# A change to a kernel

A Trainium2 kernel in Tile. Each change is traced through the code before it is run; then its result is given, and at the end why.

## The inputs

From the reference program:

~~~python
D_MODEL = 1024
BATCH = 1
SEQ = 2048
DEPTH = 1
CHUNK = 64
RWKV_HEADS = 16
RWKV_HEAD_DIM = 64
RWKV_WIDTH = RWKV_HEADS * RWKV_HEAD_DIM
DECAY_LORA = 64
ICLR_LORA = 64
S5_GROUPS = 32
S5_GROUP_DIM = 16
S5_WIDTH = S5_GROUPS * S5_GROUP_DIM
S5_STATE = 64
SHIFT_WIDTH = 3 * RWKV_WIDTH + DECAY_LORA + ICLR_LORA
IN_WIDTH = SHIFT_WIDTH + RWKV_WIDTH + 2 * S5_WIDTH + 2 * D_MODEL
SPLIT_POINTS = (SHIFT_WIDTH,
                SHIFT_WIDTH + RWKV_WIDTH,
                SHIFT_WIDTH + RWKV_WIDTH + S5_WIDTH,
                SHIFT_WIDTH + RWKV_WIDTH + 2 * S5_WIDTH,
                SHIFT_WIDTH + RWKV_WIDTH + 2 * S5_WIDTH + D_MODEL)
RWKV_SPLITS = (RWKV_WIDTH, 2 * RWKV_WIDTH, 3 * RWKV_WIDTH, 3 * RWKV_WIDTH + DECAY_LORA)
RMS_EPS = 1e-6
LNX_EPS = 64e-5
DT_MIN = 1e-3
DT_MAX = 1e-1
kernel_name = 'rwkv7_s5_gated_hybrid_block'
_first_inputs = setup_inputs
_narrow_inputs = setup_inputs
~~~

The reference program's inputs, by name, type and shape:

~~~text
x: float32 [1, 2048, 1024]
norm_g: float32 [1, 1024]
w_in: float32 [1, 1024, 7296]
mu_shift: float32 [1, 3200]
w0: float32 [1, 1024]
w_up: float32 [1, 64, 1024]
a0: float32 [1, 1024]
a_up: float32 [1, 64, 1024]
k_k: float32 [1, 1024]
k_a: float32 [1, 1024]
r_k: float32 [1, 16, 64]
lnx_g: float32 [1, 1024]
lnx_b: float32 [1, 1024]
lam_re: float32 [1, 32, 64]
lam_im: float32 [1, 32, 64]
log_dt: float32 [1, 32]
b_re: float32 [1, 32, 64, 16]
b_im: float32 [1, 32, 64, 16]
c_re: float32 [1, 32, 16, 64]
c_im: float32 [1, 32, 16, 64]
d_skip: float32 [1, 32, 16]
w_glu: float32 [1, 512, 1024]
b_glu: float32 [1, 1024]
p_a: float32 [1, 1024, 1024]
p_b: float32 [1, 512, 1024]
w_out: float32 [1, 1024, 1024]
final_g: float32 [1024]
~~~

## The kernel

This version passes the check below. Parts that the changes do not touch are left out, as marked.

~~~python
import math
from itertools import chain
from contextlib import ExitStack
import concourse.bass as bass
import concourse.tile as tile
from concourse import mybir
from concourse._compat import with_exitstack
from concourse.masks import make_identity
F32 = mybir.dt.float32
F32R = mybir.dt.float32r
AF = mybir.ActivationFunctionType
ALU = mybir.AluOpType
PSUM = bass.MemoryType.PSUM
DRAM = bass.MemoryType.DRAM
P = 128
T = 2048
D = 1024
NP = 8
TB = 512
NTB = T // TB
# ... lines 21 to 23 left out
GB = 4
# ... lines 25 to 99 left out
):
    nc = tc.nc
    pe, act, pool, sp = nc.tensor, nc.scalar, nc.gpsimd, nc.sync
# ... lines 103 to 106 left out
    w_in, w_glu, p_a, p_b, w_out = w_in[0], w_glu[0], p_a[0], p_b[0], w_out[0]
    const = ctx.enter_context(tc.tile_pool(name="const", bufs=1))
    wp = ctx.enter_context(tc.tile_pool(name="wp", bufs=2))
    psg = ctx.enter_context(tc.tile_pool(name="psg", bufs=2, space=PSUM))
    psm = ctx.enter_context(tc.tile_pool(name="psm", bufs=3, space=PSUM))
# ... lines 112 to 116 left out
    sb_d = [dtile(f"sb_d{i}", [D, TB]) for i in range(NTB)]
    ga_d = [dtile(f"ga_d{i}", [D, TB]) for i in range(NTB)]
    gb_d = [dtile(f"gb_d{i}", [512, TB]) for i in range(NTB)]
    pa_d = [dtile(f"pa_d{i}", [D, TB]) for i in range(NTB)]
# ... lines 121 to 127 left out
    ones = wp.tile([P, 4, P], F32, tag="raw", name="ones")[:, 0, :]
# ... lines 129 to 154 left out
        sp.dma_start(out=nrows, in_=norm_g[0].rearrange("(n p) -> n p", p=P))
        yield
        o = 0
        for src, n in ((mu_shift, 25), (w0, 8), (a0, 8), (k_k, 8), (k_a, 8), (r_k, 8), (lnx_g, 8), (lnx_b, 8), (d_skip, 4), (b_glu, 8)):
# ... lines 159 to 186 left out
    def dma_w(src, nk, name, alt=False):
        raws = []
        for a in range(0, nk, 4):
            if a and alt:
                raw = hp.tile([P, 4, P], F32, tag="xa", name=f"raw_{name}_{a}")
            else:
                raw = wp.tile([P, 4, P], F32, tag="raw", name=f"raw_{name}_{a}")
# ... lines 194 to 196 left out
    rest_ = []
    def split_later(hi, lo, src):
        act.copy(hi, src)
        rest_.append(lambda: dve.tensor_tensor(out=lo, in0=src, in1=hi.bitcast(F32), op=ALU.subtract))
    def split_w(raw, name, later=False):
        hi = wp.tile([P, 4, P], F32R, tag="whi", bufs=3, name=f"whi_{name}")
        lo = wp.tile([P, 4, P], F32R, tag="wlo", bufs=3, name=f"wlo_{name}")
        (split_later if later else split)(hi, lo, raw)
        return hi, lo
    def load_w(src, nk, name):
        return [split_w(raw, f"{name}_{i}") for i, raw in enumerate(dma_w(src, nk, name))]
    def gemm_g(ps, w, xs, nk, n=2):
        xhi, xlo = xs
        for k in range(nk):
            hi, lo = w[k // 4]
# ... lines 212 to 216 left out
    def gemm(ps, w, xs, nk):
        for _ in gemm_g(ps, w, xs, nk):
            pass
    def split(hi, lo, src, scale=None):
        if scale is None:
            act.copy(hi, src)
            dve.tensor_tensor(out=lo, in0=src, in1=hi.bitcast(F32), op=ALU.subtract)
        else:
            act.activation(out=hi, in_=src, func=AF.Copy, scale=scale)
            dve.scalar_tensor_tensor(out=lo, in0=src, scalar=scale, in1=hi.bitcast(F32), op0=ALU.mult, op1=ALU.subtract)
    phr = ctx.enter_context(ExitStack())
    hp = phr.enter_context(tc.tile_pool(name="hp", bufs=2, side="right"))
    phz = ctx.enter_context(ExitStack())
    zp = phz.enter_context(tc.tile_pool(name="zp", bufs=3, side="right"))
    gp = phz.enter_context(tc.tile_pool(name="gp", bufs=2, side="right"))
    ph1 = ExitStack()
    if True:
        one = ph1.enter_context(tc.tile_pool(name="one", bufs=1))
        phu = ExitStack()
        u1 = phu.enter_context(tc.tile_pool(name="u1", bufs=1, side="right"))
        sm = ph1.enter_context(tc.tile_pool(name="sm", bufs=3))
        pst = phu.enter_context(tc.tile_pool(name="pst", bufs=2, space=PSUM))
        pso = phu.enter_context(tc.tile_pool(name="pso", bufs=1, space=PSUM))
# ... lines 240 to 246 left out
        HS = (slice(0, 64), slice(64, 128))
        def drain(g):
            for _ in g:
                pass
# ... lines 251 to 260 left out
        H, XW, XA, Z, GT, U = {}, {}, {}, {}, {}, {}
# ... lines 262 to 264 left out
        def rstd(ss):
            dve.tensor_tensor(out=ss[:, 0:1], in0=ss[:, 0:1], in1=ss[:, 1:2], op=ALU.add)
            dve.tensor_scalar(out=ss[:, 0:1], in0=ss[:, 0:1], scalar1=1.0 / D, scalar2=1e-6, op0=ALU.mult, op1=ALU.add)
            pool.tensor_tensor(out=ss[:, 0:1], in0=ss[:, 0:1], in1=mhalf, op=ALU.pow)
        def turn(tb, j, q, xq):
# ... lines 270 to 273 left out
            for i in range(4):
                k = 4 * q + i
                hi, lo = hhi[:, k, j * P:(j + 1) * P], hlo[:, k, j * P:(j + 1) * P]
# ... lines 277 to 280 left out
        def phase_a_early(tb, first):
# ... lines 282 to 287 left out
            def front(j):
                ss = sss[j] = sm.tile([P, 2], F32, tag="ss", name=f"ss_{tb}_{j}")
# ... lines 290 to 305 left out
            for j in range(NJ):
                if j == 2:
                    first.split(1)
                    drain(par)
# ... lines 310 to 321 left out
        def load_x(tb, j, q):
            if tb < NTB and j < TB // P:
                t0 = tb * TB + j * P
# ... lines 325 to 330 left out
        SS = {}
        def square(tb, j, q):
# ... lines 333 to 335 left out
                SS[tb, j] = sm.tile([P, 2], F32, tag="ss", name=f"ss_{tb}_{j}")
            ss = SS[tb, j]
# ... lines 338 to 340 left out
        def phase_a_second(tb):
            new_h(tb)
            def front(j):
                if j < TB // P:
                    for q in range(2):
                        ss = square(tb, j, q)
                    rstd(ss)
                    return ss
            ss = front(0)
            yield
            for j in range(TB // P):
# ... lines 352 to 357 left out
                ss = front(j + 1)
                yield
        def phase_a_late(tb):
# ... lines 361 to 368 left out
            for j in range(TB // P):
                nxt = (tb, j + 1) if j + 1 < TB // P else (tb + 1 if tb > 1 else NTB, 0)
                ss = square(tb, j, 1)
# ... lines 372 to 381 left out
        def shift(ps, dst, ci):
            act.activation(out=dst, in_=ps, func=AF.Copy, scale=omm(ci))
            def rest():
                dve.scalar_tensor_tensor(out=dst[:, 1:TB], in0=ps[:, 0:TB - 1], scalar=mu(ci), in1=dst[:, 1:TB], op0=ALU.mult, op1=ALU.add)
                dve.scalar_tensor_tensor(out=dst[:, 0:1], in0=carry[:, ci:ci + 1], scalar=mu(ci), in1=dst[:, 0:1], op0=ALU.mult, op1=ALU.add)
                act.copy(carry[:, ci:ci + 1], ps[:, TB - 1:TB])
# ... lines 388 to 396 left out
        def settle():
            for _ in range(len(rest_)):
                rest_.pop(0)()
        class Job:
# ... lines 401 to 410 left out
            def split(self, i):
                self.dma()
                while len(self.w) <= i:
                    self.w.append(split_w(self.raws[len(self.w)], f"{self.name}_{len(self.w)}", True))
            def run(self):
# ... lines 416 to 418 left out
                for a in range(2):
                    self.split(a)
                    hi, lo = self.w[a]
# ... lines 422 to 442 left out
        def stream(js):
            js = list(js)
# ... lines 445 to 449 left out
            for i, j in enumerate(js):
                nxt = js[i + 1] if i + 1 < len(js) else None
# ... lines 452 to 478 left out
        def with_bg(js, g, gap, end=True):
# ... lines 480 to 489 left out
        def lora(tbs):
            def fin(tb, ps):
                zl = gp.tile([P, TB], F32, tag="sq", name=f"zl{tb}")
# ... lines 493 to 495 left out
                def more():
# ... lines 497 to 520 left out
        def extra(kind, i, tbs):
            c0 = base[kind] + i * P
            def fin(tb, ps):
                nm = f"{kind}{i}_{tb}"
                t = gp.tile([P, TB], F32, tag="sq", name="ex" + nm)
                if kind == "gb" or kind == "ga":
                    act.activation(out=t, in_=ps, func=AF.Tanh, scale=0.5)
                    def rest():
                        GA.add((kind, i, tb))
                        dve.scalar_tensor_tensor(out=t, in0=t, scalar=1.0, in1=ps, op0=ALU.add, op1=ALU.mult)
                        pool.dma_start(out=(gb_d if kind == "gb" else ga_d)[tb][i * P:(i + 1) * P, :], in_=t)
# ... lines 532 to 542 left out
        def load_ya(tb):
# ... lines 544 to 547 left out
            for k in range(9):
                while k < 8 and (k, tb) not in YA:
                    yield
                if k < 8:
                    raws.append(gp.tile([P, TB], F32, tag="xh", name=f"yraw{tb}_{k}"))
# ... lines 553 to 596 left out
        def prep1(p, tb):
# ... lines 598 to 605 left out
            th = u1.tile([P, TB], F32, tag="tha", name="tha" + n)
# ... lines 607 to 614 left out
            sq = gp.tile([P, TB], F32, tag="sq", name="sq" + n)
            kh = u1.tile([P, TB], F32, tag="kh", name="kh" + n)
            act.activation(out=kh, in_=th, func=AF.Identity, bias=col(49, p, pd), scale=col(41, p, pd))
            yield
            act.activation(out=sq, in_=k, func=AF.Square, scale=col(41, p))
            dve.tensor_tensor_scan(out=g, data0=smask.rearrange("p c t -> p (c t)"), data1=g, initial=0.0, op0=ALU.mult, op1=ALU.add)
            yield
            dve.scalar_tensor_tensor(out=th, in0=th, scalar=1.0, in1=k, op0=ALU.add, op1=ALU.mult)
# ... lines 623 to 625 left out
            act.activation(out=en, in_=g, func=AF.Exp, scale=-1.0)
            yield
            pss = psm.tile([P, TB], F32, tag="m", name="pss" + n)
            for c in range(NC // 2):
                pe.matmul(pss[:, 2 * c:2 * c + 2], sq[:, c * P:(c + 1) * P], onec, start=True, stop=True)
            dve.tensor_tensor(out=kh, in0=k, in1=kh, op=ALU.mult)
# ... lines 632 to 640 left out
            dve.tensor_tensor(out=bk[:, :, 1, :], in0=c3(kh), in1=c3(en), op=ALU.mult)
            dve.scalar_tensor_tensor(out=kh, in0=r, scalar=col(57, p), in1=kh, op0=ALU.mult, op1=ALU.mult)
            yield
            dve.scalar_tensor_tensor(out=bk[:, :, 0, :], in0=c3(th), scalar=col(41, p, pd2), in1=c3(en), op0=ALU.mult, op1=ALU.mult)
# ... lines 645 to 649 left out
            dve.scalar_tensor_tensor(out=ar[:, :, 1:C], in0=c3(k)[:, :, 1:C], scalar=col(49, p, pd2), in1=c3(eg)[:, :, 0:C - 1], op0=ALU.mult, op1=ALU.mult)
            dve.tensor_scalar(out=ar[:, :, 0:1], in0=c3(k)[:, :, 0:1], scalar1=col(49, p, pd2), scalar2=None, op0=ALU.mult)
            yield
            pool.tensor_tensor(out=ar[:, :, C:2 * C], in0=c3(r), in1=c3(eg), op=ALU.mult)
# ... lines 654 to 663 left out
        def post1b(p, tb):
            n = f"_{p}_{tb}"
            u = U[p, tb]
            sq = u1.tile([P, TB], F32, tag="ysq", name="ysq" + n)
            act.activation(out=sq, in_=u["y"], func=AF.Square)
            u["ysq"] = sq
            gt = GT[p, tb] = gp.tile([P, TB], F32, tag="gt", bufs=1, name="gt" + n)
            sp.dma_start(out=gt, in_=ga_d[tb][p * P:(p + 1) * P, :])
        def bcast2(dst, src):
            for h in range(2):
                sp.dma_start(out=dst[HS[h]], in_=src[h].partition_broadcast(64))
        def sums(a, b, i):
# ... lines 676 to 686 left out
            if b:
                sp.dma_start(out=sd[0:2, :], in_=rows[0:2, :])
            if a:
                sp.dma_start(out=sd[2:4, :], in_=rows[32:34, :])
            if b:
                cmp_ = sm.tile([P, 8], F32, tag="cmp", name=f"cmp{i}")
                sp.dma_start(out=cmp_, in_=sd[0:2].rearrange("r (a b) -> (r a) b", b=8))
# ... lines 694 to 697 left out
            if b:
                dve.tensor_scalar(out=cmp_, in0=cmp_, scalar1=1.0 / 64, scalar2=64e-5, op0=ALU.mult, op1=ALU.add)
                pool.tensor_tensor(out=cmp_, in0=cmp_, in1=mhalf.to_broadcast([P, 8]), op=ALU.pow)
                sp.dma_start(out=sd2.rearrange("r (a b) -> (r a) b", b=8), in_=cmp_)
# ... lines 702 to 704 left out
            if a:
                rkv_ = U[a]["rkv"] = rkb
                dve.tensor_tensor(out=rkv_, in0=rkb, in1=U[a]["v"], op=ALU.mult)
                DONE["v"] += 1
            yield
        def post2(p, tb):
            n = f"_{p}_{tb}"
            u = U.pop((p, tb))
            y = u["y"]
            dve.scalar_tensor_tensor(out=y, in0=y, scalar=col(65, p), in1=u["rs"], op0=ALU.mult, op1=ALU.mult)
            yield
            dve.scalar_tensor_tensor(out=y, in0=u["rkv"], scalar=col(73, p), in1=y, op0=ALU.add, op1=ALU.add)
            yield
            gt = GT.pop((p, tb))
            dve.scalar_tensor_tensor(out=gt, in0=y, scalar=0.5, in1=gt, op0=ALU.mult, op1=ALU.mult)
            sp.dma_start(out=ya_d[tb][p * P:(p + 1) * P, :], in_=gt)
            YA.add((p, tb))
            yield
        am = amask.rearrange("p a t -> p (a t)").unsqueeze(1)
        def prep2(p, tb):
# ... lines 725 to 729 left out
            for c2 in range(NC // 4):
# ... lines 731 to 735 left out
                cs_ = slice(4 * c2, 4 * c2 + 4)
                for h in (1, 0):
                    for i in range(4):
                        c = 4 * c2 + i
                        act.activation(out=at[HS[h], c, 0, h, :], in_=pas[h][HS[h], i, 0:C], func=AF.Copy, scale=dd[HS[h], c:c + 1])
                    h = 1 - h
                    o_ = HS[1 - h]
                    dve.tensor_tensor(out=at[o_, cs_, 0, h, :], in0=pas[h][o_, :, 0:C], in1=am[o_, :, 0:C].to_broadcast([C, 4, C]), op=ALU.mult)
                    dve.tensor_tensor(out=at[:, cs_, 1, h, :], in0=pas[h][:, :, C:2 * C], in1=am[:, :, C:2 * C].to_broadcast([P, 4, C]), op=ALU.mult)
                if c2 == 1:
                    for h in range(2):
                        for b in range(2):
                            s0 = 64 * h + 32 * b
                            sp.dma_start(out=ld[h, b].rearrange("c s t -> s c t"), in_=at[s0:s0 + 32, :, 0, h, 32 * b:32 * b + 32])
# ... lines 750 to 752 left out
            for q in range(4):
                sp.dma_start(out=ix[32 * q:32 * q + 32], in_=ldf)
            bt = up.tile([P, NC, 2, C], F32, tag="BT", name="BT" + n)
            for c2 in range(NC // 4):
                pb = psm.tile([P, 4, P], F32, tag="m", name=f"pb{n}_{c2}")
                cs_ = slice(4 * c2, 4 * c2 + 4)
                for i in range(4):
                    pe.transpose(pb[:, i, :], bk[:, 4 * c2 + i, 0:2, :].rearrange("p a s -> p (a s)"), ident)
                act.copy(bt[:, cs_, 0, :], pb[:, :, 0:C])
                for h in range(2):
                    act.copy(bt[HS[1 - h], cs_, 1, :], pb[HS[h], :, C:2 * C])
# ... lines 764 to 776 left out
            rf = u1.tile([P, 8, 32], F32, tag="RF", name="RF" + n)
            tm = u1.tile([P, 8, 32], F32, tag="TM", name="TM" + n)
            pool.memset(rf, 0.0)
            for q in range(4):
                pool.memset(rf[32 * q:32 * q + 32].rearrange("p a t -> p (a t)")[:, q:q + 36 * 7 + 1:36], 1.0)
            yield
            def solve():
                for s in range(31):
                    na, nt = s // 4 + 1, 31 - s
                    raw_dve.tensor_tensor(
                        out=tm[:, 0:na, 0:nt], in0=rf[:, 0:na, s:s + 1].to_broadcast([P, na, nt]),
                        in1=ix[:, s:s + 1, s + 1:32].to_broadcast([P, na, nt]), op=ALU.mult)
                    yield
                    raw_dve.tensor_tensor(out=rf[:, 0:na, s + 1:32], in0=rf[:, 0:na, s + 1:32], in1=tm[:, 0:na, 0:nt], op=ALU.add)
# ... lines 791 to 797 left out
            assert next(dve.chain, 1) == 1
            rd = drx.tile([2, 2, NC, 8, 4, 32], F32, tag="rd", name="rd" + n)
            rdf = rd.rearrange("h b c a q t -> (h b c) a q t")
            for q in range(4):
                sp.dma_start(out=rdf[:, :, q, :], in_=rf[32 * q:32 * q + 32])
            r64 = up.tile([P, NC, C], F32, tag="R64", name="R64" + n)
            for h in range(2):
                for b in range(2):
                    s0 = 64 * h + 32 * b
                    sp.dma_start(out=r64[s0:s0 + 32, :, 32 * b:32 * b + 32], in_=rd[h, b].rearrange("c a q t -> (a q) c t"))
# ... lines 808 to 836 left out
        def scan(p, tb):
# ... lines 838 to 840 left out
            po = u["po"] = pso.tile([P, TB], F32, tag="o", name="po" + n)
            for c in range(NC):
# ... lines 843 to 849 left out
                for h in range(2):
                    act.activation(out=us[HS[h]], in_=cur[HS[h], HS[h]], func=AF.Copy, scale=dec[HS[h]])
# ... lines 852 to 858 left out
                dve.tensor_scalar(out=cur[0:64, 0:64], in0=pu[0:64, 0:C], scalar1=dd[0:64, c:c + 1], scalar2=None, op0=ALU.mult)
                act.activation(out=cur[64:128, 64:128], in_=pu[64:128, 0:C], func=AF.Copy, scale=dd[64:128, c:c + 1])
# ... lines 861 to 864 left out
                for h in range(2):
                    if c + 1 < NC:
                        nxt = su[HS[h], c + 1, HS[h]]
                    elif tb % 2 == 0:
                        nxt = U[p, tb + 1]["su"][HS[h], 0, HS[h]]
                    else:
                        nxt = ust[HS[h], p, :]
                    (raw_dve if h == 0 else dve).scalar_tensor_tensor(out=nxt, in0=pn[HS[h], 0:C], scalar=dec[HS[h]], in1=us[HS[h]], op0=ALU.mult, op1=ALU.add)
# ... lines 873 to 875 left out
        MU, AD, SU = ALU.mult, ALU.add, ALU.subtract
        S5 = {}
        def tt(o_, a, b, op):
            dve.tensor_tensor(out=o_, in0=a, in1=b, op=op)
        def ts(o_, a, s1, op0, s2=None, op1=None):
            if op1 is None:
                dve.tensor_scalar(out=o_, in0=a, scalar1=s1, scalar2=None, op0=op0)
            else:
                dve.tensor_scalar(out=o_, in0=a, scalar1=s1, scalar2=s2, op0=op0, op1=op1)
        def s5_setup():
            pages = {}
            def st(name, shape=None, tag=None):
                shape = shape or [P, G]
                n = math.prod(shape[1:])
                key = tag or "r"
                pg = pages.get(key)
                if pg is None or pg[1] + n > TB:
                    pg = pages[key] = [zp.tile([P, TB], F32, tag=key, bufs=4 if key == "v" else 3, name="s5_" + name), 0]
                t_ = pg[0][:, pg[1]:pg[1] + n]
                pg[1] += n
                if len(shape) == 2:
                    return t_
                return t_.rearrange("p (a b) -> p a b", b=shape[2]) if len(shape) == 3 else t_.rearrange("p (a b c) -> p a b c", b=shape[2], c=shape[3])
            lam = u1.tile([G, 2, 2, C], F32, tag="kh", name="lamrows")
            for i, s in enumerate((lam_re, lam_im)):
                for j in range(2):
                    sp.dma_start(out=lam[:, i, j, :], in_=s[0])
            dt = st("dt")
            sp.dma_start(out=dt, in_=log_dt[0].partition_broadcast(P))
# ... lines 905 to 907 left out
            for i, s in enumerate((c_re, c_im)):
                cr = st(f"cl{i}", [P, 4, C], "k")
                sp.dma_start(out=cr, in_=s[0].rearrange("(a g) h p -> (g h) a p", a=4))
                crs.append(cr)
# ... lines 912 to 915 left out
            sp.dma_start(out=dcol.rearrange("(h s) g -> s h g", s=SC)[0], in_=d_skip[0].rearrange("g h -> h g"))
# ... lines 917 to 919 left out
            for i, t_ in enumerate((lr, li)):
                ps = psm.tile([P, 512], F32, tag="m", name=f"lamps{i}")
                pe.transpose(ps[:, 0:G], lam[:, i].rearrange("g a p -> g (a p)"), ident[0:G, 0:G])
                dve.tensor_copy(t_, ps[:, 0:G])
# ... lines 924 to 931 left out
            def exp_(o_, i_):
# ... lines 933 to 935 left out
                if loads:
                    t_, h_, s = loads.pop(0)
                    sp.dma_start(out=t_[64 * h_:64 * h_ + 64], in_=s[0].rearrange("g p h -> p g h"))
# ... lines 939 to 942 left out
                if loads:
                    t_, h_, s = loads.pop(0)
                    sp.dma_start(out=t_[64 * h_:64 * h_ + 64], in_=s[0].rearrange("g p h -> p g h"))
                ts(o_, t2, 1.0 / math.factorial(8), MU)
                for i in range(7, 0, -1):
                    dve.scalar_tensor_tensor(out=o_, in0=o_, scalar=1.0 / math.factorial(i), in1=t2, op0=AD, op1=MU)
                    if i % 2:
                        yield
                ts(o_, o_, 1.0, AD)
# ... lines 952 to 954 left out
                tt(o_, o_, kif, MU)
# ... lines 956 to 969 left out
            act.activation(out=t1, in_=ang, func=AF.Sin, scale=0.5)
# ... lines 971 to 1060 left out
            for i, cr in enumerate(crs):
                for a in range(4):
                    ps = psm.tile([P, 512], F32, tag="m", name=f"cps{i}_{a}")
                    pe.transpose(ps[0:64, 0:P], cr[:, a, :], ident)
                    src = ps[0:64, 0:P].rearrange("p (g h) -> p g h", h=16)
                    gs = slice(8 * a, 8 * a + 8)
                    if i == 0:
                        act.copy(cst1[0:64, gs, :], src)
                        act.activation(out=cst2[64:128, gs, :], in_=src, func=AF.Copy, scale=-1.0)
                    else:
                        act.activation(out=cst1[64:128, gs, :], in_=src, func=AF.Copy, scale=-1.0)
                        act.activation(out=cst2[0:64, gs, :], in_=src, func=AF.Copy, scale=-1.0)
# ... lines 1073 to 1090 left out
        def s5_run(gm):
            ph2 = ExitStack()
            s1 = ph2.enter_context(tc.tile_pool(name="s5c", bufs=1))
            sa = ph2.enter_context(tc.tile_pool(name="s5a", bufs=2))
# ... lines 1095 to 1101 left out
            for t_ in pps_:
                dve.memset(t_[:, 0:1], 0.0)
            def tables_e(B):
                cw = s1.tile([P, 2, GB, NCH + 1], F32, tag="cw", name=f"cw{B}")
                gs = slice(GB * B, GB * B + GB)
# ... lines 1107 to 1110 left out
                while m < NCH:
                    lo, nw = cw[:, :, :, 1:m + 1], cw[:, :, :, m + 1:2 * m + 1]
# ... lines 1113 to 1116 left out
                    if m < 64:
                        tt(tmp[:, :, :, 0:m], lo, ei, MU)
                        yield
                        tt(nw, lo, er, MU)
                        yield
                    else:
                        for g in range(GB):
                            for dst, k in ((tmp[:, :, g, 0:m], 1), (nw[:, :, g], 0)):
                                act.activation(out=dst, in_=lo[:, :, g], func=AF.Copy, scale=p4[:, q, k, GB * B + g:GB * B + g + 1])
# ... lines 1126 to 1136 left out
            def spread(b):
                ce = CE[b] = sb.tile([P, 2, GB, NCH + 1], F32, tag="ce", name=f"ce{b}")
                for j in range(2):
                    sp.dma_start(out=ce[HS[j]], in_=CW[b // 2][HS[b % 2]])
            TM_ = {}
            def tables_m(b):
                gs = slice(GB * b, GB * b + GB)
                n = f"_{b}"
                shp = [P, GB, 16, SC]
                def pw(t_, lo_):
                    return t_[:, lo_:lo_ + SC, gs].rearrange("p s g -> p g s").unsqueeze(2).to_broadcast(shp)
                def cf(t_):
                    return t_[:, gs, :].unsqueeze(3).to_broadcast(shp)
# ... lines 1150 to 1159 left out
                sp.dma_start(out=ur_, in_=us_d[b // 2][r0:r0 + 64].rearrange("(g h) s c -> (h s) g c", h=16))
# ... lines 1161 to 1175 left out
                act.activation(out=m2[:, :, 64:128], in_=ps[:, :, 0:64], func=AF.Copy, scale=-1.0)
                ks = s1.tile([P, GB, 16], F32, tag="ks", name="ks" + n)
                tt(ks, kps, dsel[:, gs, :], AD)
# ... lines 1179 to 1184 left out
                for t in range(SC):
                    pe.matmul(tps[:, t], sel[:, t, :], ks, start=True, stop=True)
                yield
                act.copy(o2[0:64], o1[64:128])
                act.activation(out=o2[64:128], in_=o1[0:64], func=AF.Copy, scale=-1.0)
# ... lines 1190 to 1201 left out
            def middle(j):
                b, g = divmod(j, GB)
                ce = CE[b]
                px = PX.pop(j)
# ... lines 1206 to 1219 left out
            def tail(j):
# ... lines 1221 to 1225 left out
                ya_, yb_ = PX2.pop(j)
# ... lines 1227 to 1229 left out
            def gelu(j):
                b, g = divmod(2 * j, GB)
                yo = hp.tile([P, 2, NCH], F32, tag="xw", name=f"yo{j}")
                act.activation(out=yo, in_=PY.pop(j), func=AF.Gelu_apprx_tanh)
                r0 = 64 * (b % 2) + 16 * g
                if b >= NB - 2:
                    for i in range(2):
                        sp.dma_start(out=YR3[0][r0 + 16 * i:r0 + 16 * i + 16, :], in_=yo[:, i, 0:TB // SC])
                sp.dma_start(out=ys_d[b // 2][r0:r0 + 32].rearrange("(g h) s c -> (h s) g c", h=16), in_=yo)
            def until(g_, done, b):
                while b not in done:
                    next(g_)
            none = iter(())
# ... lines 1243 to 1245 left out
            while 0 not in TM_ or 0 not in CW:
# ... lines 1247 to 1251 left out
                for _ in range(2):
                    if 0 not in CW:
                        next(te)
                if 0 not in TM_:
                    next(tm)
                yield
            yield 1
            sb = phz.enter_context(tc.tile_pool(name="s5b", bufs=2, side="right"))
            psy = ph2.enter_context(tc.tile_pool(name="psy", bufs=2, space=PSUM))
            psk = ph2.enter_context(tc.tile_pool(name="psk", bufs=1, space=PSUM))
            spread(0)
            for i in range(6):
                next(tm, None)
                settle()
                next(gm, None)
            settle()
# ... lines 1268 to 1271 left out
            ys0 = load_ys(0, range(3))
            YR3.append(gp.tile([P, TB], F32, tag="gt", bufs=1, name="ysraw0_3"))
            for j in range(G + 3):
# ... lines 1275 to 1277 left out
                if g == 2 and b % 2 and b + 1 < NB:
                    drain(te)
                    spread(b + 1)
                mid = middle(j) if j < G else none
                for step in range(5):
                    next(mid, None)
# ... lines 1284 to 1289 left out
                    if step == 3:
                        if g == 0 and b + 1 < NB and b:
                            drain(tm)
# ... lines 1293 to 1295 left out
                    next(tm, None)
                    next(te, None)
                    settle()
                    if j >= YJ and step in (0, 4):
                        next(ys0, None)
# ... lines 1301 to 1303 left out
                    while credit >= 1 and LEFT[0] > KEEP:
                        credit -= 1
                        next(gm, None)
            while LEFT[0] > KEEP:
                next(gm)
            drain(ys0)
            ph2.close()
        units = [(p, tb) for half in range(2) for p in range(NP) for tb in (2 * half, 2 * half + 1)]
        NU = len(units)
        exs = [("ga", 0), ("u", 0), ("ga", 1), ("u", 1), ("u", 2), ("u", 3), ("ga", 2), ("gb", 0), ("gb", 1), ("ga", 3), ("gb", 2), ("gb", 3)]
        rest = [("ma", i) for i in range(8)] + [("mb", i) for i in range(8)]
        exs += rest[:1]
        rest = rest[1:]
        for q, m in zip(range(4, 8), (2, 3, 2, 3)):
            exs += [("ga", q)] + rest[:m]
            rest = rest[m:]
        exs += rest
        h0, h1 = (0, 1), (2, 3)
        jobs = []
        it = iter(exs)
        def take(n, tbs):
            return [extra(*next(it), tbs) for _ in range(n)]
# ... lines 1326 to 1332 left out
        it = iter(exs)
        e0 = [next(it) for _ in range(NE0)]
# ... lines 1335 to 1347 left out
        ph3 = ctx.enter_context(ExitStack())
        YS, YR3 = {}, []
        def load_ys(tb, ks):
            if tb not in YS:
                if tb:
                    YS[tb] = [e0.tile([P, 4, TB], F32R, tag="ys" + t_, name=f"ys{t_}{tb}") for t_ in ("hi", "lo")]
                else:
                    YS[tb] = [hp.tile([P, 8, TB], F32R, tag="h" + t_, name=f"ys{t_}{tb}") for t_ in ("hi", "lo")]
            hi, lo = YS[tb]
            for k in ks:
                if k == 3 and tb == 0:
                    raw = YR3[0]
                elif tb:
                    raw = e0.tile([P, TB], F32, tag="ysr", bufs=2, name=f"ysraw{tb}_{k}")
                else:
                    raw = gp.tile([P, TB], F32, tag="xh", name=f"ysraw{tb}_{k}")
                if k < 3 or tb:
                    sp.dma_start(out=raw.rearrange("p (s c) -> p s c", s=SC), in_=ys_d[k][:, :, tb * 64:(tb + 1) * 64])
                yield
                split(hi[:, k, :].rearrange("p (c s) -> p c s", s=SC), lo[:, k, :].rearrange("p (c s) -> p c s", s=SC), raw.rearrange("p (s c) -> p c s", s=SC))
                yield
        def load_4(src, name, i):
            pl, tag = ((e3, "raw"), (wp, "raw"), (hp, "xa"))[i]
            raw = pl.tile([P, 4, P], F32, tag=tag, bufs=2, name=f"raw_{name}")
            pool.dma_start(out=raw, in_=src.rearrange("(k p) c -> p k c", p=P))
            return raw
        WG = {}
        def load_glu(h, m, tb):
            if (h, m, tb) not in WG:
                c0 = 512 * (h - 1) + m * P
                WG[h, m, tb] = load_4(w_glu[:, c0:c0 + P], f"glu{h}{m}_{tb}", h % 2 if tb or m > 1 else 1 + (m + h) % 2)
            return WG[h, m, tb]
        with tc.manual_schedule():
# ... lines 1381 to 1383 left out
            while (0, 0, "v") not in Z:
                next(gm)
# ... lines 1386 to 1388 left out
            for _ in prep1(*units[0]):
                next(gm)
                next(gm)
            credit = 0.0
            none = iter(())
            for n in range(-1, NU + 1):
                credit = OFF if n == 0 else credit if n > NU - 2 else 0.0
                sc = scan(*units[n]) if 0 <= n < NU else none
                p2 = prep2(*units[n + 1]) if n + 1 < NU else none
                a = units[n + 2] if n + 2 < NU else None
                b = units[n - 1] if 1 <= n else None
                a2 = units[n + 1] if n + 1 < NU else None
                p1, sg = none, none
                q2 = post2(*b) if b else none
                if n == NU - 2:
                    setup = s5_setup()
                last = n == NU
                if last:
                    post1(*b)
                    post1b(*b)
                    for _ in setup:
                        settle()
                        next(gm)
                    phup.close()
                    s5, ready = s5_run(gm), None
                for slot in range(13 if last else 24):
                    if slot == 0 and b and not last:
                        post1(*b)
                    next(sc, None)
                    if slot == 1 and b and not last:
                        while ("ga", *b) not in GA:
                            next(gm)
                        post1b(*b)
                    if slot >= 1:
                        next(p2, None)
                    settle()
                    if slot == 3 and (a2 or b):
                        sg = sums(a2, b, f"{n}")
                    if slot in (3, 4, 6 if last else 7, 11):
                        next(sg, None)
                    if a and a[1] % 2 == 0:
                        if slot == 5:
                            lraw = lora_dma(a[0])
                        if slot == 9:
                            lora_w(a[0], a[1] // 2, lraw)
                    if slot == P1 and a:
                        while (*a, "v") not in Z:
                            next(gm)
                        p1 = prep1(*a)
                    next(p1, None)
                    if slot >= (10 if last else P2):
                        next(q2, None)
                    dve.catch_up(2)
                    if (n, slot) >= (NU - 2, 7):
                        for _ in range(2 * (n - NU) + 5):
                            next(setup, None)
                    if last and not ready:
                        ready = next(s5)
                    credit += T32 if last else T31 if n == NU - 1 else T30 if n == NU - 2 else PRO if n < 0 else 1 + DOUBLE.count(slot) - SKIP.count(slot)
                    while credit >= 1:
                        if next(gm, None):
                            break
                        credit -= 1
                drain(sc)
                drain(p2)
                drain(p1)
                drain(q2)
            while not ready:
                ready = next(s5)
            phu.close()
            drain(s5)
            ph1.close()
            e3 = ph3.enter_context(tc.tile_pool(name="e3", bufs=2))
            e0 = ph3.enter_context(tc.tile_pool(name="e0", bufs=1))
            ys0 = load_ys(0, (3,))
            next(ys0)
            for m in range(2):
                for h in (2, 1):
                    load_glu(h, m, 0)
            while next(gm, 0) != 0:
                settle()
            drain(ys0)
            phz.close()
    if True:
# ... lines 1473 to 1546 stand in the diff
_OUTS = [((1, 2048, 1024), 'float32')]
def kernel(**inputs):
    import numpy as _np
    import concourse.bacc as _bacc
    import concourse.tile as _tile
    from concourse import mybir as _mybir
    from concourse.bass_utils import run_bass_kernel_spmd as _run
    nc = _bacc.Bacc("TRN2", target_bir_lowering=False, num_devices=1)
    arrays, args = {}, []
    for name in _INS:
        a = _np.ascontiguousarray(inputs[name])
        arrays[f"in_{name}_dram"] = a
        args.append(nc.dram_tensor(f"in_{name}_dram", a.shape, _mybir.dt.from_np(a.dtype), kind="ExternalInput").ap())
    for i, (shape, dtype) in enumerate(_OUTS):
        dt = _mybir.dt.from_np(_np.dtype(dtype))
        args.append(nc.dram_tensor(f"out_{i}_dram", shape, dt, kind="ExternalOutput").ap())
    with _tile.TileContext(nc) as tc:
        tile_rwkv7_s5_block(tc, *args)
    r = _run(nc, [arrays], core_ids=[0])
    got = tuple(r.results[0][f"out_{i}_dram"] for i in range(len(_OUTS)))
    return got[0]
~~~

## The check

Each version is built for the chip and then run in the instruction-level simulator with its race detector on. The run must end, and the outputs must be finite and agree with the reference within bounds. A version can fail by a data race, a semaphore race, a deadlock, NaN or inf, wrong values, a read of memory that it has not written, or a refusal by the build. The simulator fills memory that was never written with NaN and refuses most reads of bytes that still belong to an earlier tile. Tile gives a tile its slot at its first write; tiles of one tag take their slots in the order in which the code first writes them, while other ready work may be reordered; a deadlock over slots is found when the kernel is built. The race detector takes semaphore waits and drains, with what follows from them, as order. Queue order serves between TensorE's matmuls and transposes, except in the row-tile case below; on another engine it does not order a compute instruction's write after an earlier compute instruction's read, whatever the distance. It also counts as data races, when nothing orders them, two engines on one PSUM bank and 32-partition quadrant, reads included; two matmuls from different row tiles of one tiling mode into one bank and quadrant; and two Pool instructions in which different Q7 cores both read or both write the same 16 partitions, the cores being counted from each operand's start partition. A wait on an engine's compute instruction covers its earlier compute instructions. Most reads of SBUF or PSUM bytes last written under another tensor's name are refused, padding included.

## Change 1, to the kernel above

~~~diff
--- before.py
+++ after.py
@@ -1473,74 +1473,189 @@
         e2 = ph3.enter_context(tc.tile_pool(name="e2", bufs=2))
         e1 = ph3.enter_context(tc.tile_pool(name="e1", bufs=1))
         pso = ph3.enter_context(tc.tile_pool(name="psout", bufs=1, space=PSUM))
-        for tb in range(NTB):
-            if tb:
-                drain(load_ys(tb, range(4)))
-            hi, lo = YS[tb]
-            gb = e1.tile([P, 4, TB], F32, tag="gbl", name=f"gbl{tb}")
-            sp.dma_start(out=gb, in_=gb_d[tb].rearrange("(k p) t -> p k t", p=P))
-            bhi = e1.tile([P, 4, TB], F32R, tag="ybhi", name=f"ybhi{tb}")
-            blo = e1.tile([P, 4, TB], F32R, tag="yblo", name=f"yblo{tb}")
-            for m in range(4):
-                w = [split_w(load_glu(2, m, tb), f"glu2{m}_{tb}")]
-                ps = psg.tile([P, TB], F32, tag="g", name=f"pg2{m}_{tb}")
-                gemm(ps, w, (hi, lo), 4)
-                th = e2.tile([P, TB], F32, tag="gth", name=f"g2th{m}_{tb}")
+        W, RAW, GBL, YB, MH, SGT, XT, OUT, ST = {}, {}, {}, {}, {}, {}, {}, {}, {}
+        WO = []
+        def wsrc(key):
+            kind, tb, m, h = key
+            if kind == "g":
+                return load_glu(h, m, tb)
+            return load_4(p_b[:, m * P:(m + 1) * P], f"pb{m}_{tb}", m % 2)
+        def split_one(key):
+            if key in RAW:
+                kind, tb, m, h = key
+                W[key] = [split_w(RAW.pop(key), f"{kind}{h}{m}_{tb}", True)]
+        def product(key):
+            kind, tb, m, h = key
+            ps = psg.tile([P, TB], F32, tag="g", name=f"p{kind}{h}{m}_{tb}")
+            gemm(ps, W.pop(key), YS[tb] if kind == "g" else YB[tb], 4)
+            return ps
+        def load_gb(tb):
+            GBL[tb] = e1.tile([P, 4, TB], F32, tag="gbl", name=f"gbl{tb}")
+            sp.dma_start(out=GBL[tb], in_=gb_d[tb].rearrange("(k p) t -> p k t", p=P))
+        def load_sg(tb, m):
+            sg = e2.tile([P, TB], F32, tag="sgb", name=f"sgb{m}_{tb}")
+            sp.dma_start(out=sg, in_=sb_d[tb][m * P:(m + 1) * P, :])
+            pa = e2.tile([P, TB], F32, tag="pal", name=f"pal{m}_{tb}")
+            sp.dma_start(out=pa, in_=pa_d[tb][m * P:(m + 1) * P, :])
+            SGT[tb, m] = (sg, pa)
+        def halves(hi, lo, src, scale):
+            act.activation(out=hi, in_=src, func=AF.Copy, scale=scale)
+            rest_.append(lambda: dve.scalar_tensor_tensor(out=lo, in0=src, scalar=scale, in1=hi.bitcast(F32), op0=ALU.mult, op1=ALU.subtract))
+        def close(key, ps):
+            kind, tb, m, h = key
+            if kind == "g" and h == 2:
+                th = ST[m] = e2.tile([P, TB], F32, tag="gth", name=f"g2th{m}_{tb}")
                 act.activation(out=th, in_=ps, func=AF.Tanh, bias=col(57 + 4, m, pd), scale=0.5)
-                dve.scalar_tensor_tensor(out=th, in0=th, scalar=1.0, in1=gb[:, m, :], op0=ALU.add, op1=ALU.mult)
-                w = [split_w(load_glu(1, m, tb), f"glu1{m}_{tb}")]
-                ps = psg.tile([P, TB], F32, tag="g", name=f"pg1{m}_{tb}")
-                gemm(ps, w, (hi, lo), 4)
+                dve.scalar_tensor_tensor(out=th, in0=th, scalar=1.0, in1=GBL[tb][:, m, :], op0=ALU.add, op1=ALU.mult)
+            elif kind == "g":
+                th = ST.pop(m)
                 dve.scalar_tensor_tensor(out=th, in0=ps, scalar=col(85, m), in1=th, op0=ALU.add, op1=ALU.mult)
-                split(bhi[:, m, :], blo[:, m, :], th, scale=0.25)
-            if tb == 0:
-                phr.close()
-                wo = ph3.enter_context(tc.tile_pool(name="wo", bufs=1))
-                fgb = wo.tile([P, D], F32, tag="fgb", name="fgb")
-                sp.dma_start(out=fgb, in_=final_g.partition_broadcast(P))
-                whi = wo.tile([P, 8, D], F32R, tag="wohi", name="wohi")
-                wlo = wo.tile([P, 8, D], F32R, tag="wolo", name="wolo")
-                for k in range(8):
-                    raw = e2.tile([P, 8, P], F32, tag="xres", name=f"woraw{k}")
-                    rf = raw.rearrange("p k c -> p (k c)")
-                    sp.dma_start(out=rf, in_=w_out[k * P:(k + 1) * P, :])
-                    split(whi[:, k, :], wlo[:, k, :], rf)
-            mhi = e1.tile([P, 8, TB], F32R, tag="mhi", name=f"mhi{tb}")
-            mlo = e1.tile([P, 8, TB], F32R, tag="mlo", name=f"mlo{tb}")
-            for m in range(8):
-                w = [split_w(load_4(p_b[:, m * P:(m + 1) * P], f"pb{m}_{tb}", m % 2), f"pb{m}_{tb}")]
-                ps = psg.tile([P, TB], F32, tag="g", name=f"ppb{m}_{tb}")
-                gemm(ps, w, (bhi, blo), 4)
-                sg = e2.tile([P, TB], F32, tag="sgb", name=f"sgb{m}_{tb}")
-                sp.dma_start(out=sg, in_=sb_d[tb][m * P:(m + 1) * P, :])
-                pa = e2.tile([P, TB], F32, tag="pal", name=f"pal{m}_{tb}")
-                sp.dma_start(out=pa, in_=pa_d[tb][m * P:(m + 1) * P, :])
+                halves(YB[tb][0][:, m, :], YB[tb][1][:, m, :], th, 0.25)
+            else:
+                sg, pa = SGT.pop((tb, m))
                 dve.scalar_tensor_tensor(out=sg, in0=sg, scalar=1.0, in1=ps, op0=ALU.add, op1=ALU.mult)
                 dve.tensor_tensor(out=sg, in0=sg, in1=pa, op=ALU.add)
-                split(mhi[:, m, :], mlo[:, m, :], sg, scale=0.5)
-            for j in range(TB // P):
-                t0 = tb * TB + j * P
-                js = slice(j * P, (j + 1) * P)
-                xt = e2.tile([P, D], F32, tag="xres", name=f"xres{tb}_{j}")
-                sp.dma_start(out=xt, in_=x[t0:t0 + P, :])
-                sq = e2.tile([P, D], F32, tag="osq", bufs=1, name=f"osq{tb}_{j}")
-                ss = e2.tile([P, 2], F32, tag="oss", name=f"oss{tb}_{j}")
-                for q in range(2):
-                    ps = pso.tile([P, TB], F32, tag=f"out{q}", name=f"pout{tb}_{j}_{q}")
-                    qs = slice(q * 512, (q + 1) * 512)
-                    for k in range(8):
-                        pe.matmul(ps, mhi[:, k, js], whi[:, k, qs], start=(k == 0), stop=False)
-                        pe.matmul(ps, mhi[:, k, js], wlo[:, k, qs], start=False, stop=False)
-                        pe.matmul(ps, mlo[:, k, js], whi[:, k, qs], start=False, stop=(k == 7))
-                    dve.tensor_tensor(out=xt[:, qs], in0=xt[:, qs], in1=ps, op=ALU.add)
-                    act.activation(out=sq[:, qs], in_=xt[:, qs], func=AF.Square, accum_out=ss[:, q:q + 1])
-                rstd(ss)
+                halves(MH[tb][0][:, m, :], MH[tb][1][:, m, :], sg, 0.5)
+        def load_xt(tb, j):
+            t0 = tb * TB + j * P
+            XT[tb, j] = e2.tile([P, D], F32, tag="xres", name=f"xres{tb}_{j}")
+            sp.dma_start(out=XT[tb, j], in_=x[t0:t0 + P, :])
+        def out_part(tb, j, q, ks, g=False):
+            if (tb, j, q) not in OUT:
+                OUT[tb, j, q] = psg.tile([P, TB], F32, tag="g", name=f"pout{tb}_{j}_{q}") if g else pso.tile([P, TB], F32, tag=f"out{q}", name=f"pout{tb}_{j}_{q}")
+            ps = OUT[tb, j, q]
+            js, qs = slice(j * P, (j + 1) * P), slice(q * 512, (q + 1) * 512)
+            mhi, mlo = MH[tb]
+            whi, wlo = WO
+            for k in ks:
+                pe.matmul(ps, mhi[:, k, js], whi[:, k, qs], start=(k == 0), stop=False)
+                pe.matmul(ps, mhi[:, k, js], wlo[:, k, qs], start=False, stop=False)
+                pe.matmul(ps, mlo[:, k, js], whi[:, k, qs], start=False, stop=(k == 7))
+        def out_close(tb, j, q):
+            ps = OUT.pop((tb, j, q))
+            xt = XT[tb, j]
+            t0 = tb * TB + j * P
+            qs = slice(q * 512, (q + 1) * 512)
+            if q == 0:
+                ST["sq"] = e2.tile([P, D], F32, tag="osq", bufs=1, name=f"osq{tb}_{j}")
+                ST["ss"] = e2.tile([P, 2], F32, tag="oss", name=f"oss{tb}_{j}")
+            sq, ss = ST["sq"], ST["ss"]
+            dve.tensor_tensor(out=xt[:, qs], in0=xt[:, qs], in1=ps, op=ALU.add)
+            act.activation(out=sq[:, qs], in_=xt[:, qs], func=AF.Square, accum_out=ss[:, q:q + 1])
+            if q == 0:
+                return
+            rstd(ss)
+            def rest():
                 for q in range(2):
                     qs = slice(q * 512, (q + 1) * 512)
-                    dve.scalar_tensor_tensor(out=sq[:, qs], in0=xt[:, qs], scalar=ss[:, 0:1], in1=fgb[:, qs], op0=ALU.mult, op1=ALU.mult)
-                    if tb == NTB - 1 and j == TB // P - 1 or q:
-                        o_ = qs if tb == NTB - 1 and j == TB // P - 1 else slice(0, D)
+                    dve.scalar_tensor_tensor(out=sq[:, qs], in0=xt[:, qs], scalar=ss[:, 0:1], in1=ST["fgb"][:, qs], op0=ALU.mult, op1=ALU.mult)
+                    end = tb == NTB - 1 and j == TB // P - 1
+                    if end or q:
+                        o_ = qs if end else slice(0, D)
                         sp.dma_start(out=out[t0:t0 + P, o_], in_=sq[:, o_])
+            rest_.append(rest)
+        def wo_load(k):
+            raw = ST["wo", k] = e2.tile([P, 8, P], F32, tag="xres", name=f"woraw{k}")
+            sp.dma_start(out=raw.rearrange("p k c -> p (k c)"), in_=w_out[k * P:(k + 1) * P, :])
+        def wo_split(k):
+            split_later(WO[0][:, k, :], WO[1][:, k, :], ST.pop(("wo", k)).rearrange("p k c -> p (k c)"))
+        def glu(tb, m):
+            return [("g", tb, m, 2), ("g", tb, m, 1)]
+        plan = [w for m in range(4) for w in glu(0, m)]
+        for tb in range(NTB):
+            more = tb + 1 < NTB
+            for m in range(8):
+                plan.append(("b", tb, m, 0))
+                if m >= 2:
+                    plan.append(("k", tb, m - 2))
+            plan.append(("k", tb, 6))
+            if more:
+                plan += glu(tb + 1, 0)
+                plan.append(("k", tb, 7))
+                plan += [("o", tb, 1, 0, range(8)), ("o", tb, 1, 1, range(8))] + glu(tb + 1, 1)
+                plan += [("o", tb, 2, 0, range(8)), ("o", tb, 2, 1, range(8))] + glu(tb + 1, 2)
+                plan += [("o", tb, 3, 0, range(8))] + glu(tb + 1, 3) + [("o", tb, 3, 1, range(8))]
+            else:
+                plan += [("o", tb, 1, 0, range(6)), ("k", tb, 7), ("o", tb, 1, 0, range(6, 8))]
+                plan += [("o", tb, j, q, range(8)) for j in range(1, 4) for q in range(2) if (j, q) != (1, 0)]
+        keys = [w for w in plan if w[0] in "gb"]
+        ahead = iter(keys)
+        def fetch(n):
+            for _ in range(n):
+                key = next(ahead, None)
+                if key:
+                    RAW[key] = wsrc(key)
+        pend = []
+        ys_ = iter(())
+        with tc.manual_schedule():
+            fetch(4)
+            split_one(keys[0])
+            settle()
+            split_one(keys[1])
+            settle()
+            load_gb(0)
+            for item in plan:
+                kind, tb = item[0], item[1]
+                if kind == "g" and item[2] == 0 and item[3] == 2:
+                    YB[tb] = [e1.tile([P, 4, TB], F32R, tag="yb" + t_, name=f"yb{t_}{tb}") for t_ in ("hi", "lo")]
+                if kind == "b" and item[2] == 0:
+                    if tb == 0:
+                        phr.close()
+                        wo = ph3.enter_context(tc.tile_pool(name="wo", bufs=1))
+                        ST["fgb"] = wo.tile([P, D], F32, tag="fgb", name="fgb")
+                        sp.dma_start(out=ST["fgb"], in_=final_g.partition_broadcast(P))
+                        WO += [wo.tile([P, 8, D], F32R, tag="wo" + t_, name="wo" + t_) for t_ in ("hi", "lo")]
+                        wo_load(0)
+                        wo_load(1)
+                    MH[tb] = [e1.tile([P, 8, TB], F32R, tag="m" + t_, name=f"m{t_}{tb}") for t_ in ("hi", "lo")]
+                    load_sg(tb, 0)
+                nxt = []
+                if kind in "gb":
+                    ps = product(item)
+                    nxt.append(lambda item=item, ps=ps: close(item, ps))
+                    fetch(1)
+                    n = keys.index(item)
+                    if n + 2 < len(keys):
+                        split_one(keys[n + 2])
+                    if kind == "b":
+                        m = item[2]
+                        if m < 7:
+                            load_sg(tb, m + 1)
+                        if tb == 0:
+                            wo_split(m)
+                            if m < 6:
+                                wo_load(m + 2)
+                        if m == 1 and tb + 1 < NTB:
+                            load_gb(tb + 1)
+                            ys_ = load_ys(tb + 1, range(4))
+                        if m >= 2:
+                            next(ys_, None)
+                        if m == 7:
+                            load_xt(tb, 0)
+                elif kind == "k":
+                    for q in range(2):
+                        out_part(tb, 0, q, (item[2],))
+                    if item[2] == 6:
+                        for _ in ys_:
+                            pass
+                    if item[2] == 7:
+                        load_xt(tb, 1)
+                        nxt += [lambda q=q, tb=tb: out_close(tb, 0, q) for q in range(2)]
+                else:
+                    j, q = item[2], item[3]
+                    out_part(tb, j, q, item[4], tb == NTB - 1 and j == 1 and q == 0)
+                    if item[4][-1] == 7:
+                        nxt.append(lambda tb=tb, j=j, q=q: out_close(tb, j, q))
+                        if q == 0 and j + 1 < TB // P:
+                            load_xt(tb, j + 1)
+                settle()
+                for f in pend:
+                    f()
+                pend = nxt
+            settle()
+            for f in pend:
+                f()
+            settle()
 _INS = ['x', 'norm_g', 'w_in', 'mu_shift', 'w0', 'w_up', 'a0', 'a_up', 'k_k', 'k_a', 'r_k', 'lnx_g', 'lnx_b',
         'lam_re', 'lam_im', 'log_dt', 'b_re', 'b_im', 'c_re', 'c_im', 'd_skip', 'w_glu', 'b_glu', 'p_a', 'p_b',
         'w_out', 'final_g']
~~~

### Trace

1. The hunks in order. It is one hunk with many parts.
- The serial `for tb in range(NTB)` body goes. Dictionaries `W, RAW, GBL, YB, MH, SGT, XT, OUT, ST` and list `WO` replace its locals.
- `wsrc`, `split_one`, `product`: weight tiles in tag `raw` (e3, wp, hp `xa`), splits in `whi`/`wlo` (3 slots), products in `psg` tag `g` (2 banks).
- `load_gb`, `load_sg`: tags `gbl` (1 slot), `sgb` and `pal` (2 each).
- `halves`, `close`: ScalarE writes `hi` at once, and the VectorE write of `lo` goes to `rest_`. Targets are `YB` and `MH`.
- `load_xt`, `out_part`, `out_close`: tags `xres` (2), `out0`/`out1` (1 bank each), `osq` (1), `oss` (2).
- `wo_load`, `wo_split`: `w_out` rows through `xres` into `wohi`/`wolo`.
- `plan`, `keys`, `fetch`: the item order.
- The driver under `tc.manual_schedule()`: item body, then `settle()`, then the previous item's closes, then `pend = nxt`.

2. Weight staging. Item n fetches key n+4 and splits key n+2. For tb 0 the pools of keys 0 to 9 are wp, hp, hp, wp, e3, wp, e3, wp, e3, wp. Item 1 fetches key 5 into wp, where key 0 was split and settled before the loop. Item 3 fetches key 7, and key 3 was split at item 1. Item 4 fetches key 8 into e3; key 4 was split at item 2. Later keys alternate e3 and wp with the same distance, up to the last keys, where `next(ahead, None)` ends it. The raws are sound.

3. Split weights. At item n the live pairs are n, n+1 and n+2. Key n+2's `lo` leaves `rest_` in item n's `settle()`, two products before its use. Keys 0 and 1 are settled by hand. Three slots hold them, so this closes.

4. PSUM tag `g`. Product n+1 takes the other bank, and the close of n follows it in the same item. Product n+2 then finds n's bank read. In the last block `("o", 3, 1, 0, range(6))` takes a `g` bank after `k6`, when product b7 has been closed in `k5`. Banks: psg 2, psm 3, pso 2, in all 7 of 8.

5. Closing of hp. `phr.close()` comes at item 8, `("b", 0, 0, 0)`. The hp tiles are `YS[0]`, keys 1 and 2. Products 0 to 7 are emitted by then, and raws 1 and 2 were settled by item 0. No later emission touches hp.

6. Which writes feed `YB[0]` before `("b", 0, 0, 0)`? The opening plan is `[w for m in range(4) for w in glu(0, m)]`, items 0 to 7:
- item 1 is g(0, m=0, h=1), item 3 is m=1, item 5 is m=2, item 7 is m=3.
- `YB[0][..][:, m, :]` is written only by `halves(YB[tb][0][:, m, :], YB[tb][1][:, m, :], th, 0.25)`, in the close of the h=1 item.
The driver's tail is `settle()`, `for f in pend: f()`, `pend = nxt`. The close of item i is therefore emitted at the end of item i+1, and its `lo` in the `settle()` of item i+2.
- m=0: hi at the end of item 2, lo in item 3.
- m=2: item 5, hi at the end of item 6, lo in item 7.
- m=3: item 7, hi at the end of item 8, lo in item 9.

7. When is the block read? Item 8 is `("b", 0, 0, 0)`. Its body runs `ps = product(item)`, which calls `gemm(ps, W.pop(key), YS[tb] if kind == "g" else YB[tb], 4)`. `gemm` drains `gemm_g` on the spot over `for k in range(nk)` with nk = 4, so k = 3 reads `YB[0]` hi and lo block 3. These matmuls stand before item 8's `settle()` and before its `pend` loop. Could something earlier have written block 3? `YB[0]` is a fresh pair of e1 tiles made at item 0, and `close` is its only writer. The body of item 8 before `product` only closes hp, makes `wo` tiles, loads `w_out` rows and makes `MH`. Lines 212 to 216, the matmul body, are left out, but `gemm_g` receives only `ps`, `w`, `xs` and `nk`. Nothing it is given runs the pending close, which sits in the driver's local `pend`. The old code emitted `split(bhi[:, m, :], blo[:, m, :], th, scale=0.25)` for all four m before the first p_b product, so this is new.

8. Could a dependency bring the write forward? Dependencies follow the access history in code order. The ScalarE write of `YB[0]` hi block 3 is traced after the read, so it becomes a write that waits for the read. The matmul has no producer for those 512 columns, on any schedule.

9. The same boundary for tb = 1. The plan ends `glu(1, 3) + [("o", 0, 3, 1, ...)]`, then `("b", 1, 0, 0)`. The close of g(1, 3, 1) is emitted in the `o` item, so hi is in time. Its `lo` sits in `rest_` until the `settle()` after product b(1,0). The product thus reads `lo` block 3 too early there as well; tb 2 and 3 repeat it.

10. `MH`: the order is b0, b1, b2, k0. b0's hi comes in b1 and its lo in b2, before k0. b7 is closed in `k5` and settled in `k6`, before `k7`. This distance of two items is what step 7 lacks.

11. `YS[tb+1]`: `load_ys` advances six times for m = 2 to 7 and is exhausted in `k6`, before glu(tb+1, 0). Its one-slot tags were last read by the previous glu products. Sound.

12. `xres` and `out0`. `wo_load(m + 2)` is emitted before the settle that reads raw m through VectorE. `out_part(tb, 1, 0)` is emitted before the close of (tb, 0, 0). In each case the waiting SP or TensorE instruction depends on VectorE work whose own producers are earlier, so no cycle among engines appears. Whether the manual schedule accepts a first write ahead, in code order, of the old tile's last read is not shown by the printed lines. It remains a smaller risk of a build refusal over slots.

13. Weighing. The read in step 7 is certain: the first p_b product takes block 3 of both halves of `YB[0]` before any instruction writes them. e1 is opened late, after the pools of phase one closed, so these bytes are either never written or another tile's data. The check fails this read in either case; the former bytes hold the simulator's NaN. That read precedes any NaN in an output, and step 9 would give trouble only later. The forecast is a read of unwritten or foreign bytes, with a slot deadlock at build as the lesser alternative.

Verdict before the run: it reads memory that it has not written, or goes out of bounds (chance of passing: 4 in 100).

### Result

The version read memory that it had not written, or went out of bounds.

~~~text
RuntimeError: Attempt to read data for sbuf tensor ybhi0_26619 (id: 2954) accessed memory that's potentially conflicting with
  - o1_6_26236 (line 1181, id: 2887)
  - ce7_26294 (line 1138, id: 2898)
~~~

## Trying a fix

Steps 6, 7 and 9 found it: the refused `ybhi0_26619` is the hi tile of `YB[0]`; `o1_6_26236` and `ce7_26294` are earlier owners. Every `("b", tb, 0, 0)` needs the outstanding closes and both remainders emitted before `product(item)`; that boundary serves all four blocks.

~~~diff
--- before.py
+++ after.py
@@ -1600,4 +1600,9 @@
                     YB[tb] = [e1.tile([P, 4, TB], F32R, tag="yb" + t_, name=f"yb{t_}{tb}") for t_ in ("hi", "lo")]
                 if kind == "b" and item[2] == 0:
+                    settle()
+                    for f in pend:
+                        f()
+                    pend = []
+                    settle()
                     if tb == 0:
                         phr.close()
~~~

For tb 0 the flush emits the close of g(0,3,1), then its `lo`; for later blocks the first `settle()` emits the pending `lo`, and the last `out_close` follows. All four blocks of `YB` are thus written before the product. No tile or bank is added, and emptying `pend` prevents a second close. The run reached its reads, so the build accepted the old slot order. The remaining risk is a later fault in the output pipeline or at a pool boundary. Chance of passing: 85 in 100.

The patched version passed the check.

The pass confirms that flushing before the p_b product closes the fault; the patched version was not run on a chip. The cause's "Every" is too wide: for tb 1 to 3 the pending close is `out_close(tb - 1, 3, 1)`, which the product does not need, so the first `settle()` alone suffices. No line was tested alone.

## Why change 1 failed

A write traced after a read is no producer for it: Tile takes dependencies from the order in which the code makes its accesses. A deferred close and its `lo` must therefore be emitted before the first matmul that reads the block they write. The old code had all four `split(bhi[:, m, :], ...)` calls before the first p_b product. A chip would be harmed: the matmul would consume stale bytes for a quarter of the contraction (not run).

The trace in hindsight. Steps 6 and 7 decided it, and their conclusion holds.

Step 7 has one false phrase, "only closes hp, makes `wo` tiles, loads `w_out` rows and makes `MH`": the body also loads `final_g` and calls `load_sg(tb, 0)`. Neither writes `YB[0]`. Step 4's sentence that the close of n follows product n+1 in the same item is false where a `k` or `o` item stands between the two products: the close then comes in that item, before product n+1, so the bank is still read in time.

The message settles step 13's alternative: bytes that conflict with other tiles, not NaN. Step 12's doubt over slots is settled by the patched version, which was built and passed with `wo_load(m + 2)` still ahead of the deferred read of raw m, and `out_part` ahead of the close.

Step 9's second fault, the late `lo` for tb 1 to 3, was not reached by the failing run; in the patched version the first added `settle()` emits that `lo` before the product.

To carry over. When a software pipeline defers closes and low halves to later items, count for each consumer the item in which its last operand block is traced, especially where a chain of products is followed directly by the first product that contracts over all their results.
